# A change to a kernel

A Trainium2 kernel in Tile. Each change is traced through the code before it is run; then its result is given, and at the end why.

## The inputs

From the reference program:

~~~python
D_MODEL = 1024
BATCH = 1
SEQ = 256
DEPTH = 2
N_A_LAYERS = DEPTH // 2
N_B_LAYERS = DEPTH - N_A_LAYERS
A_HEADS = 8
A_HEAD_DIM = 128
A_WIDTH = A_HEADS * A_HEAD_DIM
A_CONV = 4
A_CHUNK = 64
B_HEADS = 16
B_GROUPS = 2
B_HPG = B_HEADS // B_GROUPS
B_HEAD_DIM = 64
B_WIDTH = B_HEADS * B_HEAD_DIM
N_BRANCH = 3
L_CMP = 32
CMP_STRIDE = 16
CMP_HIDDEN = 256
L_SLC = 64
N_SEL = 16
WINDOW = 512
Q_BLOCK = 64
NUM_BUCKETS = 32
MAX_DISTANCE = 128
EPS = 1e-6
NEG_INF = -1e30
SEL_BOOST = 1e9
CHUNK = 64
N_MIXERS = 2
N_SB_LAYERS = (DEPTH + 1) // 2
N_RG_LAYERS = DEPTH // 2
SB_HEADS = 16
SB_HEAD_DIM = D_MODEL // SB_HEADS
Q_BLOCK_2 = 128
RG_WIDTH = D_MODEL
RG_BLOCKS = 16
RG_BLOCK_DIM = RG_WIDTH // RG_BLOCKS
RG_CONV = 4
RG_C = 8.0
D_FF = 4 * D_MODEL
_drawn_inputs = setup_inputs
def setup_inputs(seed=0):
    out = dict(first_inputs(seed))
    for name, value in second_inputs(seed + 1).items():
        if name != "x":
            out[name + "_2"] = value
    return out
def setup_inputs(seed=0):
    import zlib
    import numpy as np
    out = dict(_drawn_inputs(seed))
    spreads = {}
    factors = {'rel_bias': 4.528,
     'ada_b': 2.994,
     'norm_g': 6.985,
     'a_onorm_g': 8.0,
     'kv_norm_g': 8.0,
     'cmp_pos_k': 8.0,
     'cmp_pos_v': 8.0,
     'cmp_k_w1': 4.197,
     'cmp_k_w2': 4.169,
     'norm_mix_2': 5.027,
     'norm_mlp_2': 3.659,
     'rg_conv_b_2': 5.342,
     'rg_b_a_2': 64.0,
     'rg_b_x_2': 49.05,
     'norm_final_2': 7.561}
    for name, (base, spread) in spreads.items():
        noise = np.random.default_rng([zlib.crc32(name.encode()), seed]).standard_normal(out[name].shape)
        drawn = base * np.exp(spread * noise) if base else spread * noise
        out[name] = __import__('jax').numpy.asarray(drawn.astype(out[name].dtype))
    for name, factor in factors.items():
        out[name] = (out[name] * factor).astype(out[name].dtype)
    return out
~~~

## The kernel

This version passes the check below. Parts that the changes do not touch are left out, as marked.

~~~python
import math
from contextlib import ExitStack
import numpy as np
import concourse.bass as bass
import concourse.tile as tile
from concourse import mybir
from concourse._compat import with_exitstack
F32 = mybir.dt.float32
F32R = mybir.dt.float32r
AF = mybir.ActivationFunctionType
OP = mybir.AluOpType
PSUM = bass.MemoryType.PSUM
DRAM = bass.MemoryType.DRAM
P = 128
T = 256
NB = 8
D = 1024
BIG = 1e30
EPS = 1e-6
NC = 15
_V = {}
def _vec_layout():
    at = 0
    for name, n in [
        ("ada_b0", 24), ("ada_b1", 24), ("norm_g0", 8), ("norm_g1", 8), ("kv_g", 8), ("final_g", 8),
        ("mix0", 8), ("mix1", 8), ("mlp0", 8), ("mlp1", 8), ("norm_final", 8), ("aconv", 96), ("rconv", 32),
        ("rconv_b", 8), ("rb_a", 8), ("rb_x", 8), ("lam", 8), ("onorm", 1), ("pos_k", 16), ("pos_v", 16),
        ("dt", 1), ("alog", 1),
    ]:
        _V[name] = (at, n)
        at += n
    return at
NV = _vec_layout()
_C = {}
def _const_layout():
    at = 0
    for name, n in [
        ("ident", 128), ("dmask", 128), ("lvl", 512), ("lv0", 32), ("bd32", 128), ("idp", 32), ("sel127", 128),
        ("flip", 128), ("rowmask", 1), ("sbmask", 384), ("lrev", 128),
    ]:
        _C[name] = (at, n)
        at += n
    return at
NCST = _const_layout()
def _consts():
    c = np.zeros((P, NCST), np.float32)
    def put(name, a):
        at, n = _C[name]
        c[:, at:at + n] = np.asarray(a, np.float32).reshape(P, n)
# ... lines 50 to 71 left out
def _bias_consts():
# ... lines 73 to 79 left out
    for k in range(384):
        if d[k] >= 0:
            c[b[k], k] = 1.0
        else:
            c[32:, k] = BIG
    return c
@with_exitstack
def block_kernel(ctx, tc, I, out, stop=None):
    nc = tc.nc
    pe, act, dve, pool, sync = nc.tensor, nc.scalar, nc.vector, nc.gpsimd, nc.sync
    cst = ctx.enter_context(tc.tile_pool(name="cst", bufs=1))
    wp = ctx.enter_context(tc.tile_pool(name="wp", bufs=4))
    xp = ctx.enter_context(tc.tile_pool(name="xp", bufs=2))
    sp = ctx.enter_context(tc.tile_pool(name="sp", bufs=2))
    psm = ctx.enter_context(tc.tile_pool(name="psm", bufs=2, space=PSUM))
    psd = ctx.enter_context(tc.tile_pool(name="psd", bufs=6, space=PSUM))
    dram = ctx.enter_context(tc.tile_pool(name="dram", bufs=1, space=DRAM))
    vec = cst.tile([P, NV], F32, name="vec")
    sync.dma_start(vec, I["vecs"])
    cc = cst.tile([P, NCST - 512], F32, name="cc")
    ones = cst.tile([P, P], F32, name="ones")
    pool.memset(ones, 1.0)
    def V(name, i=None):
        at, n = _V[name]
        return vec[:, at:at + n] if i is None else vec[:, at + i:at + i + 1]
    def C(name, a=0, n=None):
        at, m = _C[name]
        return cc[:, at + a:at + (m if n is None else a + n)]
    ident = C("ident")
    def bank():
        return psd.tile([P, 512], F32, name="bk")
    def load(name, u, p=None):
        raw = p.tile([P, D], F32, name="raw") if p else wp.tile([P, D], F32, name="raw", bufs=6)
        sync.dma_start(raw, I[name][u])
        return raw
    def split_w(raw_u, eng=None, p=wp):
        b = 4
        H = p.tile([P, 1024], F32R, name="wH", bufs=b)
        L = p.tile([P, 1024], F32R, name="wL", bufs=b)
        act.activation(H, raw_u, AF.Copy)
        (eng or dve).tensor_tensor(L, raw_u, H, OP.subtract)
        return H, L
    def units(name, us, on_pool=lambda u: False, ahead=1, raw=(), first=()):
        yield from first[:-ahead]
        q = list(first[-ahead:])
        for i, u in enumerate(us):
            q.append(split_w(raw[i] if i < len(raw) else load(name, u), pool if on_pool(u) else dve))
            if len(q) > ahead:
                yield q.pop(0)
        yield from q
    PE_ORDER = {mybir.EngineType.PE}
    early = []
    def ahead_of(name=None, us=()):
        if name:
            early.append([split_w(load(name, u), pool, wx) for u in us])
    clock = [0.0]
    queue = []
    def start(gen, wait=0.0):
        queue.append([clock[0] + wait, gen])
    def later(wait, cost, fn):
        def gen():
            fn()
            yield cost, None
        start(gen(), wait)
    def spend(cost):
        clock[0] += cost
        while queue:
            e = min(queue, key=lambda e: e[0])
            if e[0] > clock[0]:
                break
            cost, wait = next(e[1], (0.0, None))
            clock[0] += cost
            if wait is None:
                queue.remove(e)
            else:
                e[0] = clock[0] + wait
    def drain():
        while queue:
            spend(0.1)
    def proj(ps, W, X):
        for k in range(NB):
            proj_k(ps, W, X, k)
            spend(0.327)
    def proj_many(pss, Ws, X):
        for k in range(NB):
            for ps, W in zip(pss, Ws):
                proj_k(ps, W, X, k)
    def proj_k(ps, W, X, k, fresh=True, last=True):
        h, l = [w[:, k * P:(k + 1) * P] for w in W]
        xH, xL = X[0][k], X[1][k]
        pe.matmul(ps, h, xH, start=fresh and k == 0, stop=False)
        pe.matmul(ps, h, xL, start=False, stop=False)
        pe.matmul(ps, l, xH, start=False, stop=last and k == NB - 1)
    def split_x(x, k, g=None, tag="x"):
        H = xp.tile([P, T], F32R, name=f"{tag}H{k}")
        L = xp.tile([P, T], F32R, name=f"{tag}L{k}")
        if g is None:
            act.activation(H, x, AF.Copy)
            dve.tensor_tensor(L, x, H, OP.subtract)
        else:
            act.activation(H, x, AF.Copy, scale=g)
            dve.scalar_tensor_tensor(L, x, g, H, OP.mult, OP.subtract)
        return H, L
    def split_all(xs, g=None, tag="x"):
        r = [split_x(x, k, None if g is None else g(k), tag) for k, x in enumerate(xs)]
        return [a for a, _ in r], [b for _, b in r]
    def add_split(X, x, k, g=None):
        for a, b in zip(X, split_x(x, k, g)):
            a.append(b)
    def proj_t(ps, Ws, X, t, nk, n, u0=0, pin=False):
        for u, (H, L) in enumerate(Ws):
            for i in range(nk):
                k = (u0 + u) * nk + i
                h, l = H[:, i * n:(i + 1) * n], L[:, i * n:(i + 1) * n]
                s = slice(t * P, (t + 1) * P)
                first = pe.matmul(ps, X[0][k][:, s], h, start=(k == 0), stop=False)
                if pin and u + i == 0:
                    tc.keep_in_program_order(first)
                pe.matmul(ps, X[1][k][:, s], h, start=False, stop=False)
                pe.matmul(ps, X[0][k][:, s], l, start=False, stop=(k == NB - 1))
    class OutProj:
        def __init__(self, name, n=NB, on_pool=lambda u: False):
            self.u, self.n, self.k = units(name, range(n), on_pool), n, 0
            self.acc = None
        def step(self, y):
            if self.acc is None:
                self.acc = [p.tile([P, 512], F32, name=m).rearrange("p (a t) -> p a t", a=2)
                            for p, m in ((psm, "mm"), (psm, "mm"), (psd, "bk"), (psd, "bk"))]
            H, L = next(self.u)
            yH, yL = y
            end = self.k == self.n - 1
            for n in range(NB):
                o = self.acc[n // 2][:, n % 2, :]
                s = slice(n * P, (n + 1) * P)
                pe.matmul(o, H[:, s], yH, start=self.k == 0 and n % 2 == 0, stop=False)
                pe.matmul(o, H[:, s], yL, start=False, stop=False)
                pe.matmul(o, L[:, s], yH, start=False, stop=end and n % 2 == 1)
                spend(0.327)
            self.k += 1
        def out(self, n):
            return self.acc[n // 2][:, n % 2, :]
    def rsqrt(y, x, tag):
        n = int(np.prod(x.shape[1:]))
        t = sp.tile([P, 2, 16], F32, name=tag + "n")
        hx, t = t[:x.shape[0], 0, :n], t[:x.shape[0], 1, :n]
        if len(x.shape) == 3:
            hx, t = [v.rearrange("p (a b) -> p a b", a=x.shape[1]) for v in (hx, t)]
        i32 = mybir.dt.int32
# ... lines 228 to 230 left out
        for _ in range(3):
            if n <= 2:
# ... lines 233 to 235 left out
                for i in range(n):
                    c = slice(i, i + 1)
                    dve.scalar_tensor_tensor(y[:, c], t[:, c], 1.5, y[:, c], OP.add, OP.mult)
            else:
                dve.tensor_tensor(t, y, y, OP.mult)
                dve.tensor_tensor(t, t, hx, OP.mult)
                dve.scalar_tensor_tensor(y, t, 1.5, y, OP.add, OP.mult)
    def row_of(ps, col):
        return pe.transpose(ps, col.to_broadcast([P, P]), ident)
    class Stats:
        def __init__(self, n=1):
            self.ps = bank()[:, 0:2 * n].rearrange("p (t n) -> p t n", t=2)
            self.acc = []
        def square(self, x, k, g=1.0):
            s = xp.tile([P, T], F32, name=f"h{k}", bufs=1)
            act.activation(s, x, AF.Square, scale=g)
            if k:
                pool.tensor_tensor(self.acc[-1], self.acc[-1], s, OP.add)
            else:
                self.acc.append(s)
        def squares(self, xs, g=None):
            for k, x in enumerate(xs):
                self.square(x, k, g(k) if g else 1.0)
        def add(self, x, k):
            s = xp.tile([P, T], F32, name=f"h{k}", bufs=1)
            act.activation(s, x, AF.Square)
            for t in range(2):
                pe.matmul(self.ps[:, t, :], s[:, t * P:(t + 1) * P], ones[:, 0:1], start=k == 0 and t == 0, stop=k == NB - 1 and t == 1)
        def sums(self):
            for i, sq in enumerate(self.acc):
                for t in range(2):
                    pe.matmul(self.ps[:, t, i:i + 1], sq[:, t * P:(t + 1) * P], ones[:, 0:1], start=True, stop=True)
        def rstd_cols(self, tag):
            ms = sp.tile([P, 2], F32, name="ms")
            dve.tensor_scalar(ms, self.ps[:, :, 0], 1.0 / D, EPS, OP.mult, OP.add)
            rc = sp.tile([P, 2], F32, name=tag + "c")
            rsqrt(rc, ms, "ms")
            return rc
        def rstd(self, tag):
            rc = self.rstd_cols(tag)
            return rows_of(rc, tag), rc
    def rows_of(rc, tag):
        ps = psd.tile([P, T], F32, name="bk")
        for t in range(2):
            tc.keep_in_program_order(row_of(ps[:, t * P:(t + 1) * P], rc[:, t:t + 1]))
        r = sp.tile([P, T], F32, name=tag)
        act.activation(r, ps, AF.Copy)
        return r
    def lockstep(lanes, n=1):
        for _ in range(n):
            for l in list(lanes):
                if next(l, 1) == 1:
                    lanes.remove(l)
    def finish(xs):
        for k in range(NB):
            sync.dma_start(out[:, k, :], xs[k])
    def table(name):
        tc.keep_in_program_order(act.preload_act_table_set(name))
    table("natural_log_exp_and_others")
    crow = wp.tile([P, D], F32, name="raw", bufs=6)
    sync.dma_start(crow, I["c"].partition_broadcast(P))
    sil = cst.tile([P, D], F32, name="sil")
# ... lines 298 to 300 left out
    mods = [cst.tile([P, 24], F32, name=f"mod{l}") for l in range(2)]
    def ada(l, u, p=None):
        raw = load("ada", 24 * l + u, p)
        dve.tensor_tensor_reduce(out=raw, in0=raw, in1=sil, scale=1.0, scalar=V(f"ada_b{l}", u), op0=OP.mult, op1=OP.add,
                                 accum_out=mods[l][:, u:u + 1])
    def scale_(l, k):
        return mods[l][:, 2 * k:2 * k + 1]
    def shift_(l, k):
        return mods[l][:, 2 * k + 1:2 * k + 2]
    def gate_(l, k):
        return mods[l][:, 16 + k:17 + k]
    with ExitStack() as ph:
        ph.enter_context(tc.manual_schedule(engines={mybir.EngineType.PE, mybir.EngineType.SP}))
        dp = ph.enter_context(tc.tile_pool(name="dp", bufs=1))
        gs = dp.tile([P, NB], F32, name="gs")
        gb = dp.tile([P, NB], F32, name="gb")
        wba = dp.tile([P, NB, 64], F32, name="wba")
        with tc.tile_pool(name="ap", bufs=7) as ap:
            sync.dma_start(cc[:, 0:P], I["consts"][:, 0:P])
            x = []
            xa = xp.tile([P, NB, T], F32, name="r", bufs=1)
# ... lines 322 to 326 left out
            X = [], []
            for k in range(NB):
# ... lines 329 to 338 left out
                if k in (1, 2, 3):
                    for i in range(2):
                        u = len(w0)
                        w0.append(split_w(load("a_in", u), pool if i else dve, ap if u > 1 else wp))
                hk = xp.tile([P, T], F32, name=f"h{k}", bufs=1)
                pool.tensor_tensor(hk, x[k], rs, OP.mult)
                dve.scalar_tensor_tensor(gs[:, k:k + 1], scale_(0, k), 1.0, V("norm_g0", k), OP.add, OP.mult)
                act.activation(hk, hk, AF.Identity, bias=shift_(0, k), scale=gs[:, k:k + 1])
                add_split(X, hk, k)
                h.append(hk)
                if k == 3:
                    sync.dma_start(wba, I["w_ba"])
                for j in range(4) if k == 3 else [k] if k > 3 else []:
                    for i in range(6):
                        proj_k(ps0[i], w0[i], X, j, fresh=i % 2 == 0, last=i % 2 == 1)
                    pe.matmul(ba, wba[:, j, :], h[j], start=(j == 0), stop=(j == NB - 1))
            sync.dma_start(cc[:, P:], I["consts"][:, P:NCST - 512])
        order = list(range(24, 26)) + list(range(6, 24)) + list(range(26, 32))
        wu = units("a_in", order, on_pool=lambda u: True, raw=[load("a_in", u) for u in order[:6]])
        dq = ph.enter_context(tc.tile_pool(name="dq", bufs=2))
        coef = dp.tile([64, 1], F32, name="coef")
        lg = dp.tile([64, T], F32, name="lg")
        t1 = dp.tile([64, T], F32, name="lgt")
# ... lines 362 to 375 left out
        gcd = dram.tile([8, T], F32, name="gcd")
        sync.dma_start(gcd, lg[ar, :])
        E = dp.tile([P, 8, 2, P], F32, name="E")
        sync.dma_start(E, bass.AP(tensor=gcd[:].tensor, offset=gcd[:].offset, ap=[[0, P], [T, 8], [1, T]]))
        cb = dp.tile([P, 2, 64], F32, name="cb")
        gc = cb[:, :, 32:40]
        ngc = dp.tile([P, 2, 8], F32, name="ngc")
        eg = dp.tile([P, 8], F32, name="eg")
        egl = dp.tile([P, 8], F32, name="egl")
        fac = dp.tile([P, 2, 4, 2, 2], F32, name="fac")
        beta = dp.tile([P, 2, 8], F32, name="beta")
        pool.memset(fac, 128.0 ** -0.5)
        def decay():
            pcb = psd.tile([P, 2, 64], F32, name="bk")
# ... lines 390 to 398 left out
            pgl = psd.tile([P, 8], F32, name="bk")
# ... lines 400 to 404 left out
        awc = dp.tile([P, 96], F32, name="awc")
        dve.tensor_scalar(awc, V("aconv"), 0.5, None, OP.mult)
        ong = dp.tile([P, 1], F32, name="ong")
        dve.tensor_scalar(ong, V("onorm"), 0.5, None, OP.mult)
        qkv = {}
        oh = dp.tile([P, 4, 4], F32, name="oh")
        pool.memset(oh, 0.0)
        for i in range(4):
            pool.memset(oh[:, i, i:i + 1], 1.0)
        prow = {}
        def qkv_block(pr, i):
# ... lines 416 to 418 left out
            else:
                ps = psm.tile([P, T], F32, name="mm")
                proj(ps, next(wu), X)
            y = dq.tile([P, T], F32, name="cv", bufs=3)
            w = [awc[:, b + 24 * t:b + 24 * t + 1] for t in range(4)]
# ... lines 424 to 426 left out
            f = dq.tile([P, T], F32, name=f"qkv{i}", bufs=4 if i in (2, 3) else 2)
# ... lines 428 to 431 left out
            if i < 4:
                sq = dq.tile([P, T], F32, name="sq", bufs=3)
                act.activation(sq, f, AF.Square)
                def sums():
                    if i == 0:
                        prow[pr] = bank()
                    pe.matmul(prow[pr][0:4, 0:T], oh[:, i], sq, start=i == 0, stop=i == 3)
                    if i == 3:
                        start(prepare(pr, pr % 2), 0.5)
                later(4.5 if pr else 8.0, 0.43, sums)
        lv = C("lvl").rearrange("p (n b t) -> p n b t", n=4, b=4)
        bd32 = C("bd32").rearrange("p (b t) -> p b t", b=4)
        idp = C("idp")
        hc = [(h2, c) for h2 in range(2) for c in range(2)]
        def prepare(pr, lane):
# ... lines 447 to 449 left out
            col = dq.tile([P, 4, 2, 4], F32, name=f"col{lane}")
            rr, rf, xs = col[:, 0], col[:, 1], col[:, 2]
            nr = dq.tile([P, T], F32, name="sq", bufs=3)[0:4]
# ... lines 453 to 463 left out
            with tc.issue_after(last.ins):
                for d in hd:
                    pool.tensor_tensor(E[:, d], E[:, d], dm, OP.add)
                    for c in range(2):
                        act.activation(E[:, d, c], E[:, d, c], AF.Exp, bias=ngc[:, c, d:d + 1])
            yield 0.1, 3.5
            ma = dq.tile([P, 2, 2, 2, P], F32, name=f"ma{lane}")
            kq = dq.tile([P, 2, 2, 2, P], F32, name="kq", bufs=1)
# ... lines 472 to 481 left out
            rv = dq.tile([P, 2, 3, P], F32, name=f"rv{lane}")
# ... lines 483 to 498 left out
            q1 = dq.tile([P, 2, P], F32, name=f"q1{lane}")
# ... lines 500 to 503 left out
        def four(a):
            return a.unsqueeze(1).to_broadcast([P, 4, 32])
        def delta(pr, lane):
# ... lines 507 to 509 left out
            mb = dq.tile([P, 4, P], F32, name=f"mb{lane}", bufs=1)
            dve.tensor_tensor(mb, ma[:, :, :, 0, :].rearrange("p h c t -> p (h c) t"),
                              C("bd32").unsqueeze(1).to_broadcast([P, 4, P]), OP.mult)
            uc = dq.tile([P, 2, 4, 32], F32, name=f"qs{lane}", bufs=1)
# ... lines 514 to 520 left out
            for n in range(1, 5):
# ... lines 522 to 524 left out
                z = dq.tile([P, 4, 4, 32], F32, name=f"z{lane}", bufs=1)
# ... lines 526 to 535 left out
            pz = bank()[:, 0:P].rearrange("p (n t) -> p n t", n=4)
            for i, (h2, c) in enumerate(hc):
                for e, o in zip(ev, od):
                    pe.matmul(pz[o, i], ma[e, h2, c, 0, o], uc[e, 1, i], start=True, stop=True)
            z = dq.tile([P, 4, 64], F32, name=f"vn0{lane}", bufs=1)[:, :, 0:32]
            for o in od:
                act.activation(z[o], pz[o], AF.Copy)
            u = dq.tile([P, 4, P], F32, name=f"mb{lane}", bufs=1)
            ti = dq.tile([P, 4, 64], F32, name=f"S{lane}", bufs=1)[0:64]
# ... lines 545 to 558 left out
            pw = bank()[:, 0:T].rearrange("p (n t) -> p n t", n=4)
            for i, (h2, c) in enumerate(hc):
                pe.matmul(pw[64:128, i], ma[0:64, h2, c, 0, 64:128], ti[:, i], start=True, stop=True)
            w = dq.tile([P, 4, 64], F32, name=f"qs{lane}", bufs=1)
# ... lines 563 to 571 left out
            vn0 = dq.tile([P, 2, P], F32, name=f"vn0{lane}", bufs=1)
# ... lines 573 to 577 left out
            S = dq.tile([P, 2, P], F32, name=f"S{lane}", bufs=1)
# ... lines 579 to 585 left out
            r1 = dq.tile([P, 2, P], F32, name=f"z{lane}", bufs=1)
# ... lines 587 to 592 left out
            qs = dq.tile([P, 2, P], F32, name=f"qs{lane}", bufs=1)
# ... lines 594 to 599 left out
            vn1 = dq.tile([P, 2, P], F32, name=f"S{lane}", bufs=1)
# ... lines 601 to 607 left out
            o = dq.tile([P, 2, 3, P], F32, name=f"rv{lane}")[:, :, 0:2]
            ss = dq.tile([P, 2, 2, 2], F32, name=f"ss{lane}")
            act.activation(o[:, 0], po[:, 0], AF.Copy)
            dve.tensor_tensor(o[:, 1], po[:, 1], qs, OP.add)
            for c in range(2):
                for h2 in range(2):
                    act.activation(sp.tile([P, T], F32, name="sq")[:, 0:P], o[:, c, h2, :], AF.Square, accum_out=ss[:, 0, c, h2:h2 + 1])
# ... lines 615 to 626 left out
            oT = dq.tile([P, 2, T], F32, name=f"ma{lane}")
# ... lines 628 to 631 left out
        def z_block(hd):
            ps = psm.tile([P, T], F32, name="mm")
            proj(ps, next(wu), X)
            e = xp.tile([P, T], F32, name=f"h{hd}", bufs=1)
            act.activation(e, ps, AF.Tanh, scale=0.5)
            dve.scalar_tensor_tensor(e, e, 1.0, ps, OP.add, OP.mult)
            return e
        sz = []
        for pr in range(4):
            for i in range(6):
                qkv_block(pr, i)
                if pr == 0 and i < 2:
                    sz.append(z_block(i))
            if pr < 2:
                start(delta(pr, pr % 2))
        ys = []
        op = OutProj("a_out", on_pool=lambda u: True)
        def y_split():
            hd = len(ys)
            if hd < len(sz) and o_all[hd // 2] is not None:
                y = dq.tile([P, T], F32, name="cv", bufs=3)
                dve.tensor_tensor(y, o_all[hd // 2][:, hd % 2, :], sz[hd], OP.mult)
                ys.append(split_x(y, hd, ong))
        for hd in range(2, 8):
            sz.append(z_block(hd))
            y_split()
        for hd in range(8):
            while len(ys) <= hd:
                spend(0.1)
                y_split()
# ... lines 662 to 669 left out
        S = [], []
# ... lines 671 to 676 left out
    with ExitStack() as ph:
        np_ = ph.enter_context(tc.tile_pool(name="np", bufs=1))
        cs = ExitStack()
        cp = cs.enter_context(tc.tile_pool(name="cp", bufs=1))
        bc = cp.tile([48, 384], F32, name="bc")
        sync.dma_start(bc[0:32], I["bias_c"][0:32])
        rbm = cp.tile([16, 384], F32, name="rbm")
        sync.dma_start(rbm, I["bias_c"][32:48])
        rb = cp.tile([32, 16], F32, name="rb")
# ... lines 686 to 689 left out
        bd = dram.tile([16, 384], F32, name="bd")
        sync.dma_start(bd, rbm)
        Bn = np_.tile([P, 16, T], F32, name="Bn")
        for a in range(0, 16, 4):
            src = bd[a:a + 4, :]
            sync.dma_start(Bn[:, a:a + 4, :], bass.AP(tensor=src.tensor, offset=src.offset,
                                                      ap=[[1, P], [384, 4], [1, T]]))
        ku = units("kv_b", range(4), on_pool=lambda u: True)
        kps = [bank()[:, 0:T] for _ in range(4)]
        for i in (0, 2):
            proj_many(kps[i:i + 2], [next(ku), next(ku)], S)
            if i == 0:
                st.sums()
# ... lines 703 to 706 left out
        VV = np_.tile([P, 2, T], F32, name="VV")
        vu = list(units("kv_v", range(2), on_pool=lambda u: True))
        vps = [psm.tile([P, T], F32, name="mm") for _ in range(2)]
        rs, rc = st.rstd("rs")
        for t in range(2):
            proj_t(vps[t], vu, S, t, 4, T, pin=True)
        gs = np_.tile([P, NB], F32, name="gs")
        h = []
        X = [], []
        for k in range(NB):
            hk = xp.tile([P, T], F32, name=f"h{k}", bufs=1)
# ... lines 718 to 720 left out
            add_split(X, hk, k)
            h.append(hk)
        for t in range(2):
            act.activation(VV[:, t, :], vps[t], AF.Copy, scale=rc[:, t:t + 1])
        KK = cp.tile([P, 2, T], F32, name="KK")
# ... lines 726 to 728 left out
        def stack_k(x, name):
            H = [np_.tile(list(x.shape), F32R, name=f"{name}{g}") for g in range(2)]
            L = np_.tile(list(x.shape), F32R, name=f"{name}L")
            for g in range(2):
                act.activation(H[g][half[g]], x[half[g]], AF.Copy)
                act.activation(H[g][half[1 - g]], x[half[g]], AF.Copy)
                dve.tensor_tensor(L[half[g]], x[half[g]], H[g][half[g]], OP.subtract)
            return H, L
        def score(ps, q, g, k):
            pe.matmul(ps, q, k[0], start=True, stop=False)
            pe.matmul(ps, q[half[g]], k[1], start=False, stop=True)
        KH, KL = stack_k(KK, "KK")
        tk = [cp.tile([P, 2, T], F32, name=f"tk{i}") for i in range(2)]
        for i in range(2):
            for g in range(2):
                r = slice(64 * g, 64 * g + 64)
                dve.tensor_tensor(tk[i][0:64, g, :], kps[i][r], rs[r], OP.mult)
                dve.tensor_tensor(tk[i][64:128, g, 0:T - 1], kps[i][r, 1:], rs[r, 1:], OP.mult)
        kc = cp.tile([P, 16], F32, name="kc")
        pool.memset(kc, 0.0)
        vc = np_.tile([16, P], F32, name="vc")
        w2 = np_.tile([P, 2, 2, 64], F32, name="w2")
        sync.dma_start(w2, I["cmp_w2"])
        def compress(i):
            blk = cp.tile([P, 16, 2, 16], F32, name="blk", bufs=2)
            pool.memset(blk, 0.0)
            for g in range(2):
                tv = tk[i][:, g, :].rearrange("p (c i w) -> p i c w", i=8, w=2)
                for a in range(2):
                    pos = V("pos_v" if i else "pos_k")[:, 8 * a:8 * a + 8]
                    pool.tensor_tensor(blk[:, 8 * a:8 * a + 8, g, 0:NC], tv[:, :, a:a + NC, 0],
                                       pos.unsqueeze(2).to_broadcast([P, 8, NC]), OP.add)
            blk = blk.rearrange("p m g c -> p m (g c)")
            b2 = cp.tile([P, 16, 2, 32], F32R, name="b2", bufs=2)
            act.activation(b2[:, :, 0], blk, AF.Copy)
            dve.tensor_tensor(b2[:, :, 1], blk, b2[:, :, 0], OP.subtract)
            ps = bank()[0:64, 0:T]
            for u, (H, L) in enumerate(units("cmp_w1", range(4 * i, 4 * i + 4), on_pool=lambda u: u%2==0)):
                for m in range(4):
                    c = slice(m * T, m * T + T)
                    def high(**k):
                        pe.matmul(ps, b2[:, 4 * u + m].rearrange("p a c -> p (a c)"), H[:, c], **k)
                    if u + m == 0:
                        high(start=True, stop=False)
                    pe.matmul(ps[0:32], b2[:, 4 * u + m, 0], L[:, c], start=False, stop=False)
                    if u + m > 0:
                        high(start=False, stop=u + m == 6)
                yield 0.86, 3.0
            hd = cp.tile([32, T], F32, name="hd", bufs=2)
            act.activation(hd, ps[32:64], AF.Copy)
            dve.tensor_tensor(hd, hd, ps[0:32], OP.add)
            ht = cp.tile([32, T], F32, name="ht", bufs=2)
            act.activation(ht, hd, AF.Tanh, scale=0.5)
            dve.scalar_tensor_tensor(ht, ht, 1.0, hd, OP.add, OP.mult)
            yield 0.0, 2.2
            pht = bank().rearrange("p (a t) -> p a t", a=2)
            for hh in range(2):
                pe.transpose(pht[:, hh, 0:32], ht[:, hh * P:hh * P + P], ident[0:32, 0:32])
            hs = cp.tile([P, 2, 32], F32, name="hs", bufs=2)
            act.activation(hs, pht[:, :, 0:32], AF.Copy)
            yield 0.2, 0.6
            pc = bank()
            for g in range(2):
                for hh in range(2):
                    b = hs[:, hh, g * 16:g * 16 + NC]
                    if i == 0:
                        pe.matmul(pc[64 * g:64 * g + 64, 0:NC], w2[:, 0, hh, :], b, start=(hh == 0), stop=(hh == 1))
                    else:
                        pe.matmul(pc[0:NC, 64 * g:64 * g + 64], b, w2[:, 1, hh, :], start=(hh == 0), stop=(hh == 1))
            if i == 0:
                act.activation(kc[:, 0:NC], pc[:, 0:NC], AF.Copy, scale=0.5)
                kcs.extend(stack_k(kc, "kc"))
            else:
                act.activation(vc[0:NC], pc[0:NC, 0:P], AF.Copy, scale=0.5)
            yield 0.9, None
        wg = cp.tile([P, NB, 48], F32, name="wg")
        sync.dma_start(wg, I["w_gate"])
        G = np_.tile([P, 2, 3, 16], F32, name="G")
        def gates():
            pg = bank()
            for t in range(2):
                for k in range(NB):
                    pe.matmul(pg[:, 48 * t:48 * t + 48], h[k][:, t * P:(t + 1) * P], wg[:, k, :],
                              start=(k == 0), stop=(k == NB - 1))
            gr = cp.tile([P, 96], F32, name="gr")
            act.activation(gr, pg[:, 0:96], AF.Copy)
            yield 3.4, 0.6
            pg = bank()
            pe.matmul(pg[:, 0:96], C("flip"), gr, start=True, stop=True)
            act.activation(G.rearrange("p t b h -> p (t b h)"), pg[:, 0:96], AF.Tanh, scale=0.5)
            dve.tensor_scalar(G, G, 1.0, 0.25, OP.add, OP.mult)
            dve.tensor_scalar(G[:, 0, 0, :], G[:, 0, 0, :], C("rowmask"), None, OP.mult)
            yield 0.2, None
        kcs = []
        seq = [0, 1, 2, 3]
        for j in range(NB):
            seq.extend(range(8 + 3 * j, 11 + 3 * j))
            if j < 4:
                seq.append(4 + j)
        bu = units("b_in", seq, ahead=1, on_pool=lambda u: False)
        q = []
        def query():
            j = len(q)
            ps = psm.tile([P, T], F32, name="mm")
            proj(ps, next(bu), X)
            qj = [np_.tile([P, T], F32R, name=f"q{j}{g}") for g in range(2)]
            for g in range(2):
                a, b, c = [v.rearrange("p (t x) -> p t x", t=2) for v in (qj[g][half[g]], qj[g][half[1 - g]], ps[half[g]])]
                act.activation(a, c[:, :, ::-1], AF.Copy, scale=-0.125)
                dve.scalar_tensor_tensor(b, c[:, :, ::-1], -0.125, a, OP.mult, OP.subtract)
            q.append(qj)
        ph.enter_context(tc.manual_schedule(engines=PE_ORDER))
        start(compress(0), 2.0)
        for j in range(4):
            query()
            if j == 1:
                start(compress(1), 2.0)
            if j == 2:
                start(gates(), 0.0)
        drain()
        cs.close()
        nq = ph.enter_context(tc.tile_pool(name="nq", bufs=2))
        y_all = [None] * NB
        flip = C("flip")
        def heads(j):
            N0 = nq.tile([P, 2, 288], F32, name="N0")
            N1 = nq.tile([P, 2, 512], F32, name="N1")
            st = nq.tile([P, 2, 2, 2, 3], F32, name="st")
            mn, sm = st[:, 0], st[:, 1]
            Pv = []
            for g in range(2):
                hd = 8 * g + j
# ... lines 861 to 866 left out
                B = Bn[:, hd, :]
# ... lines 868 to 872 left out
                ]
                Pv.append(pv)
                for t in range(2):
                    for b in range(3):
# ... lines 877 to 886 left out
            for g in range(2):
                for t in range(2):
                    for b in range(3):
                        n = Pv[g][t][b][0]
                        (dve if t else pool).tensor_scalar(n, n, sm[:, g, t, b:b + 1], None, OP.mult)
            yield 1.1, 9
            pts = []
            for g in range(2):
                pt = nq.tile([P, 2, 384], F32, name="pt")
                pc_ = nq.tile([16, T], F32, name="pc")
                for b in range(2):
# ... lines 898 to 903 left out
                    if b == 0:
                        act.activation(pt[:, b, :], tb[:, 0:384], AF.Copy)
                    else:
                        dve.tensor_copy(pt[:, b, :], tb[:, 0:384])
                    act.activation(pc_[0:n, b * P:b * P + P], tb[0:n, 384:512], AF.Copy)
                pts.append((pt, pc_))
                yield 0.9, 0.8
            oA, oB = bank().rearrange("p (a t) -> p a t", a=2), bank()
            for g in range(2):
                r = slice(64 * g, 64 * g + 64)
                pt, pc_ = pts[g]
                for b in range(2):
                    v0, v1 = VV[:, 0, b * P + 64 * g:b * P + 64 * g + 64], VV[:, 1, b * P + 64 * g:b * P + 64 * g + 64]
                    pe.matmul(oA[r, b, 0:P], v0, pt[:, b, 0:P], start=True, stop=True)
                    pe.matmul(oA[r, b, P:T], v0, pt[:, b, P:T], start=True, stop=False)
                    pe.matmul(oA[r, b, P:T], v1, pt[:, b, T:], start=False, stop=True)
                pe.matmul(oB[r, 0:P], vc[0:7, r], pc_[0:7, 0:P], start=True, stop=True)
                pe.matmul(oB[r, P:T], vc[0:NC, r], pc_[0:NC, P:T], start=True, stop=True)
                if g == 0:
                    yield 1.1, 0.6
            y = nq.tile([P, T], F32, name="y")
            t1 = nq.tile([P, T], F32, name="yt")
            dve.tensor_tensor(y, oA[:, 0, :], sz[j][1], OP.mult)
            dve.tensor_tensor(t1, oA[:, 1, :], sz[j][2], OP.mult)
            pool.tensor_tensor(y, y, t1, OP.add)
            dve.tensor_tensor(t1, oB[:, 0:T], sz[j][0], OP.mult)
            pool.tensor_tensor(y, y, t1, OP.add)
            y_all[j] = split_x(y, j)
            yield 1.1, None
        sz = []
        for j in range(NB):
            start(heads(j))
            zz = []
            for b in range(3):
                ps = psm.tile([P, T], F32, name="mm")
                proj(ps, next(bu), X)
                e = nq.tile([P, T], F32, name=f"sz{b}")
                act.activation(e, ps, AF.Tanh, scale=0.5)
                dve.scalar_tensor_tensor(e, e, 1.0, ps, OP.add, OP.mult)
                zz.append(e)
                if b == 2:
                    sz.append(zz)
            if j < 4:
                query()
            ada(1, 16 + j)
        op = OutProj("b_out")
        while op.k < 8:
            while y_all[op.k] is None:
                spend(0.1)
            op.step(y_all[op.k])
        drain()
        st = Stats(2)
        fg = np_.tile([P, NB], F32, name="fg")
        dve.tensor_tensor(fg, V("final_g"), V("mix0"), OP.mult)
        S = [], []
        for k in range(NB):
            dve.scalar_tensor_tensor(x[k], op.out(k), gate_(1, k), x[k], OP.mult, OP.add)
            add_split(S, x[k], k, fg[:, k:k + 1])
            st.square(x[k], k)
        st.squares(x, lambda k: V("final_g", k))
    if stop == "B":
        return finish(x)
    wx = ctx.enter_context(tc.tile_pool(name="wx", bufs=4))
    with ExitStack() as ph:
        np_ = ph.enter_context(tc.tile_pool(name="bp", bufs=1))
        nq = ph.enter_context(tc.tile_pool(name="bq", bufs=2))
        cm = np_.tile([P, 512], F32, name="cm")
        sync.dma_start(cm, I["consts"][:, NCST - 512:])
        sbmask, lrev = cm[:, 0:384], cm[:, 384:]
        VV = np_.tile([P, 2, D], F32, name="VV")
        vps = []
        for c in range(2):
            ps = [bank() if c else psm.tile([P, 512], F32, name="mm") for _ in range(2)]
            for u, W in enumerate(units("sb_v", range(4 * c, 4 * c + 4))):
                for t in range(2):
                    proj_t(ps[t], [W], S, t, 2, 512, u)
            vps.append(ps)
            if c == 0:
                st.sums()
        nn = sp.tile([P, 4, 2], F32, name="nn")
# ... lines 984 to 999 left out
        y_all = [None] * NB
        su = units("sb_qk", range(16))
        table("natural_log_exp_and_others")
        sp8 = cst.tile([P, 2, NB], F32, name="sp8")
# ... lines 1004 to 1009 left out
        def sb_heads(j, q, k):
            zm = nq.tile([P, 2, 384], F32, name="zm")
            sf = nq.tile([P, 2, 384], F32, name="sf")
# ... lines 1013 to 1024 left out
            for g in range(2):
                rb_ = bank()
                pe.matmul(rb_[:, 0:384], lrev, sf[:, g, :], start=True, stop=False)
                pe.matmul(rb_[:, P:T], ones, sf[:, g, T:], start=False, stop=True)
                dve.tensor_tensor(zm[:, g, :], zm[:, g, :], rb_[:, 0:384], OP.subtract)
            act.activation(zm, zm, AF.Exp)
            yield
            ob = bank()
            for g in range(2):
# ... lines 1034 to 1036 left out
                pe.matmul(ob[r, 0:P], v0, zm[:, g, 0:P], start=True, stop=True)
                pe.matmul(ob[r, P:T], v0, zm[:, g, P:T], start=True, stop=False)
                pe.matmul(ob[r, P:T], v1, zm[:, g, T:], start=False, stop=True)
            y_all[j] = split_x(ob[:, 0:T], j)
        lanes = []
        for j in range(NB):
            qk = []
            for i in range(2):
                ps = psm.tile([P, T], F32, name="mm")
                proj(ps, next(su), S)
                f = nq.tile([P, T], F32, name=f"qk{i}", bufs=3)
                dve.scalar_tensor_tensor(f, ps, 1.0 if i else 0.125, rs, OP.mult, OP.mult)
                qk.append(f)
                lockstep(lanes, 1)
            lanes.append(sb_heads(j, *qk))
        ahead_of("mlp1_0", range(4))
        op = OutProj("sb_o")
# ... lines 1054 to 1060 left out
        S = [], []
# ... lines 1062 to 1067 left out
    def mlp(l, S, st, g_next, *then):
        nf = 32
        with tc.tile_pool(name=f"mp{l}", bufs=2) as mp, tc.manual_schedule(engines=PE_ORDER):
            w1u = units(f"mlp1_{l}", range(4, nf), first=early.pop())
            ps = [bank()[:, 0:T] for _ in range(3)]
            proj_many(ps, [next(w1u) for _ in range(3)], S)
            st.sums()
            rc = st.rstd_cols("rs")
            ps.append(bank()[:, 0:T])
            proj(ps[3], next(w1u), S)
            r = rows_of(rc, "rs")
            op = OutProj(f"mlp2_{l}", nf)
            us = []
            def square(ps):
                re = mp.tile([P, T], F32, name="re")
                u = mp.tile([P, T], F32, name="u")
                dve.tensor_tensor(re, ps, r, OP.mult)
                dve.scalar_tensor_tensor(u, re, 0.0, re, OP.max, OP.mult)
                uH = mp.tile([P, T], F32R, name="uH", bufs=6)
                uL = mp.tile([P, T], F32R, name="uL", bufs=6)
                act.activation(uH, u, AF.Copy)
                dve.tensor_tensor(uL, u, uH, OP.subtract)
                us.append((uH, uL))
            for f in range(4, nf):
                p = bank()[:, 0:T]
                proj(p, next(w1u), S)
                if f == 4:
                    for q in ps:
                        square(q)
                op.step(us.pop(0))
                square(p)
                if f == nf - 6:
                    ahead_of(*then)
            for u in us:
                op.step(u)
            st = Stats()
            S = [], []
            for k in range(NB):
                dve.tensor_tensor(x[k], op.out(k), x[k], OP.add)
                if g_next:
                    add_split(S, x[k], k, V(g_next, k))
                else:
                    st.add(x[k], k)
            if g_next:
# ... lines 1112 to 1116 left out
    with ExitStack() as ph:
        np_ = ph.enter_context(tc.tile_pool(name="rp", bufs=1))
        nq = ph.enter_context(tc.tile_pool(name="rq", bufs=2))
        bdw = [np_.tile([P, NB, P], F32, name=f"bd{i}") for i in range(2)]
        for i in range(2):
            sync.dma_start(bdw[i], I["rg_bd"][i])
        hb = np_.tile([P, 2, NB], F32, name="hb")
        dve.tensor_scalar(hb[:, 0], V("rb_a"), 0.5, None, OP.mult)
        dve.tensor_scalar(hb[:, 1], V("rb_x"), 0.5, None, OP.mult)
        ph.enter_context(tc.manual_schedule(engines=PE_ORDER))
        ru = units("rg_in", list(range(9, 16, 2)) + list(range(0, 16, 2)), on_pool=lambda u: u != 9, first=early.pop())
        first = [bank()[:, 0:T] for _ in range(3)]
        proj_many(first, [next(ru) for _ in range(3)], S)
        st.sums()
        rc = st.rstd_cols("rs")
        first.append(bank()[:, 0:T])
        proj(first[3], next(ru), S)
        rs = rows_of(rc, "rs")
        bt, y_all = [None] * NB, [None] * NB
        def evacuate(ps):
            xr = nq.tile([P, T], F32, name="xr", bufs=6)
            dve.tensor_tensor(xr, ps, rs, OP.mult)
            return xr
        def recurrent(k, xr, wait):
            at = _V["rconv"][0] + k
            w = [vec[:, at + 8 * t:at + 8 * t + 1] for t in range(4)]
            xc = nq.tile([P, T], F32, name="xc", bufs=4)
# ... lines 1144 to 1146 left out
            def gates():
                pr = bank().rearrange("p (a t) -> p a t", a=2)
                ri = nq.tile([P, 2, T], F32, name="ri")
                for a in range(2):
                    pe.matmul(pr[:, a, :], bdw[a][:, k, :], xc, start=True, stop=True)
                for a in range(2):
                    act.activation(ri[:, a, :], pr[:, a, :], AF.Tanh, bias=hb[:, a, k:k + 1], scale=0.5)
                wv = nq.tile([P, T], F32, name="wv")
                a_ = np_.tile([P, T], F32, name=f"a{k}")
                dve.tensor_scalar(wv, ri[:, 0, :], 1.0, sp8[:, 1, k:k + 1], OP.add, OP.mult)
                act.activation(a_, wv, AF.Exp, scale=-1.0)
                act.activation(wv, wv, AF.Tanh)
                m_ = np_.tile([P, T], F32, name=f"m{k}")
                last[0] = act.activation(m_, a_, AF.Square)
                dve.scalar_tensor_tensor(m_, m_, 1.0, wv, OP.add, OP.mult)
                b_ = np_.tile([P, T], F32, name=f"b{k}")
                dve.scalar_tensor_tensor(b_, ri[:, 1, :], 1.0, xc, OP.add, OP.mult)
                bt[k] = a_, m_, b_
            later(wait, 0.87, gates)
        def scan(k):
            a_, m_, b_ = bt[k]
            with tc.issue_after(last[0].ins):
                last[0] = act.activation(m_, m_, AF.Sqrt, scale=0.0625)
            dve.tensor_tensor(b_, b_, m_, OP.mult)
            dve.tensor_tensor_scan(b_, a_, b_, 0.0, OP.mult, OP.add)
        def gelu(k, u):
            t1 = nq.tile([P, T], F32, name="t1")
            act.activation(t1, u, AF.Square)
            dve.tensor_scalar(t1, t1, 0.044715, 1.0, OP.mult, OP.add)
            dve.tensor_tensor(t1, t1, u, OP.mult)
            with tc.issue_after(last[0].ins):
                act.activation(t1, t1, AF.Tanh, scale=math.sqrt(2.0 / math.pi))
            dve.scalar_tensor_tensor(u, t1, 1.0, u, OP.add, OP.mult)
            b_ = bt[k][2]
            dve.tensor_tensor(u, b_, u, OP.mult)
            y_all[k] = split_x(u, k)
        last = [None]
        xrs = [evacuate(p) for p in first]
        for k in range(4, NB):
            ps = psm.tile([P, T], F32, name="mm")
            proj(ps, next(ru), S)
            xrs.append(evacuate(ps))
            for i in (2 * k - 8, 2 * k - 7):
                recurrent(i, xrs[i], 4.5)
        ahead_of("mlp1_1", range(4))
        us = []
        op = OutProj("rg_o")
        for k in range(NB):
            ps = psm.tile([P, T], F32, name="mm")
            proj(ps, next(ru), S)
            us.append(evacuate(ps))
            if k == 3:
                drain()
                for i in range(NB):
                    scan(i)
                for i in range(k):
                    gelu(i, us[i])
            if k >= 3:
                gelu(k, us[k])
        for k in range(NB):
            op.step(y_all[k])
        st = Stats()
        S = [], []
# ... lines 1210 to 1221 left out
    for k in range(NB):
        (pool if k in (3, 7) else dve).tensor_tensor(x[k], x[k], rs, OP.mult)
    for k in range(0, NB, 2):
        (act if k % 4 else sync).dma_start(out[:, k:k + 2, :], xa[:, k:k + 2, :])
def _pack_b(w):
    k, n = w.shape
    return w.reshape(k // P, P, n // P, P).transpose(2, 1, 0, 3).reshape(n // P, P, k)
def _fm(v):
    return np.asarray(v).reshape(-1, P).T
def pack(inp):
    g = {k: np.asarray(v) for k, v in inp.items()}
    A = {}
    A["x"] = g["x"][0].T.reshape(NB, P, T).transpose(1, 0, 2)
    vecs = np.zeros((P, NV), np.float32)
    def put(name, a):
        at, n = _V[name]
        vecs[:a.shape[0], at:at + n] = a
    for l in range(2):
        put(f"ada_b{l}", _fm(g["ada_b"][l])[:, [x for k in range(NB) for x in (8 + k, k)] + list(range(16, 24))])
        put(f"norm_g{l}", _fm(g["norm_g"][l]))
        put(f"mix{l}", _fm(g["norm_mix_2"][l]))
# ... lines 1243 to 1263 left out
    A["bias_c"] = _bias_consts()
    order = [x for k in range(NB) for x in (8 + k, k)] + list(range(16, 24))
    cols = np.concatenate([np.arange(P * x, P * x + P) for x in order])
    A["ada"] = g["ada_w"][:, :, cols].transpose(0, 2, 1).reshape(48, P, D)
# ... lines 1268 to 1277 left out
    def pack_t(w, kb):
        n = D // kb
        w = w.reshape(NB // kb, kb, P, w.shape[1] // n, n).transpose(3, 0, 2, 1, 4)
        return w.reshape(-1, P, D)
    w = g["kv_w"]
    col = lambda i: w[:, i * P:(i + 1) * P]
    A["kv_b"] = _pack_b(np.concatenate([col(0), col(1), col(2), col(4)], 1))
    A["kv_v"] = pack_t(np.concatenate([col(3), col(5)], 1), 4)
# ... lines 1286 to 1293 left out
    blk = lambda i, j: qz[i][:, j * P:(j + 1) * P]
# ... lines 1295 to 1305 left out
        for hd in range(16):
# ... lines 1307 to 1314 left out
def kernel(**inputs):
    import concourse.bacc as bacc
    from concourse.bass_utils import run_bass_kernel_spmd
    arrays = pack(inputs)
    nc = bacc.Bacc("TRN2", target_bir_lowering=False, num_devices=1)
    I = {k: nc.dram_tensor(k, a.shape, mybir.dt.from_np(a.dtype), kind="ExternalInput").ap() for k, a in arrays.items()}
    out = nc.dram_tensor("out", (P, NB, T), F32, kind="ExternalOutput").ap()
    with tile.TileContext(nc, schedule_with_timeline_sim=True) as tc:
        block_kernel(tc, I, out)
    r = run_bass_kernel_spmd(nc, [arrays], core_ids=[0])
    y = r.results[0]["out"]
    return np.ascontiguousarray(y.transpose(1, 0, 2).reshape(D, T).T).reshape(1, T, D)
~~~

## The check

Each version is built for the chip and then run in the instruction-level simulator with its race detector on. The run must end, and the outputs must be finite and agree with the reference within bounds. A version can fail by a data race, a semaphore race, a deadlock, NaN or inf, wrong values, a read of memory that it has not written, or a refusal by the build. The simulator fills memory that was never written with NaN and refuses most reads of bytes that still belong to an earlier tile. Tile gives a tile its slot at its first write; tiles of one tag take their slots in the order in which the code first writes them, while other ready work may be reordered; a deadlock over slots is found when the kernel is built.

## Change 1, to the kernel above

~~~diff
--- before.py
+++ after.py
@@ -112,18 +112,17 @@
         raw = p.tile([P, D], F32, name="raw") if p else wp.tile([P, D], F32, name="raw", bufs=6)
         sync.dma_start(raw, I[name][u])
         return raw
-    def split_w(raw_u, eng=None, p=wp):
-        b = 4
+    def split_w(raw_u, eng=None, p=wp, b=4):
         H = p.tile([P, 1024], F32R, name="wH", bufs=b)
         L = p.tile([P, 1024], F32R, name="wL", bufs=b)
         act.activation(H, raw_u, AF.Copy)
         (eng or dve).tensor_tensor(L, raw_u, H, OP.subtract)
         return H, L
-    def units(name, us, on_pool=lambda u: False, ahead=1, raw=(), first=()):
+    def units(name, us, on_pool=lambda u: False, ahead=1, raw=(), first=(), **k):
         yield from first[:-ahead]
         q = list(first[-ahead:])
         for i, u in enumerate(us):
-            q.append(split_w(raw[i] if i < len(raw) else load(name, u), pool if on_pool(u) else dve))
+            q.append(split_w(raw[i] if i < len(raw) else load(name, u), pool if on_pool(u) else dve, **k))
             if len(q) > ahead:
                 yield q.pop(0)
         yield from q
@@ -750,7 +749,7 @@
         w2 = np_.tile([P, 2, 2, 64], F32, name="w2")
         sync.dma_start(w2, I["cmp_w2"])
         def compress(i):
-            blk = cp.tile([P, 16, 2, 16], F32, name="blk", bufs=2)
+            blk = cp.tile([P, 16, 2, 16], F32, name="blk")
             pool.memset(blk, 0.0)
             for g in range(2):
                 tv = tk[i][:, g, :].rearrange("p (c i w) -> p i c w", i=8, w=2)
@@ -759,11 +758,11 @@
                     pool.tensor_tensor(blk[:, 8 * a:8 * a + 8, g, 0:NC], tv[:, :, a:a + NC, 0],
                                        pos.unsqueeze(2).to_broadcast([P, 8, NC]), OP.add)
             blk = blk.rearrange("p m g c -> p m (g c)")
-            b2 = cp.tile([P, 16, 2, 32], F32R, name="b2", bufs=2)
+            b2 = cp.tile([P, 16, 2, 32], F32R, name=f"b2")
             act.activation(b2[:, :, 0], blk, AF.Copy)
             dve.tensor_tensor(b2[:, :, 1], blk, b2[:, :, 0], OP.subtract)
             ps = bank()[0:64, 0:T]
-            for u, (H, L) in enumerate(units("cmp_w1", range(4 * i, 4 * i + 4), on_pool=lambda u: u%2==0)):
+            for u, (H, L) in enumerate(units("cmp_w1", range(4 * i, 4 * i + 4), on_pool=lambda u: u%2==0, ahead=2, p=cp, b=3)):
                 for m in range(4):
                     c = slice(m * T, m * T + T)
                     def high(**k):
@@ -773,18 +772,18 @@
                     pe.matmul(ps[0:32], b2[:, 4 * u + m, 0], L[:, c], start=False, stop=False)
                     if u + m > 0:
                         high(start=False, stop=u + m == 6)
-                yield 0.86, 3.0
-            hd = cp.tile([32, T], F32, name="hd", bufs=2)
+                yield 0.86, 2.0
+            hd = cp.tile([32, T], F32, name="hd")
             act.activation(hd, ps[32:64], AF.Copy)
             dve.tensor_tensor(hd, hd, ps[0:32], OP.add)
-            ht = cp.tile([32, T], F32, name="ht", bufs=2)
+            ht = cp.tile([32, T], F32, name="ht")
             act.activation(ht, hd, AF.Tanh, scale=0.5)
             dve.scalar_tensor_tensor(ht, ht, 1.0, hd, OP.add, OP.mult)
             yield 0.0, 2.2
             pht = bank().rearrange("p (a t) -> p a t", a=2)
             for hh in range(2):
                 pe.transpose(pht[:, hh, 0:32], ht[:, hh * P:hh * P + P], ident[0:32, 0:32])
-            hs = cp.tile([P, 2, 32], F32, name="hs", bufs=2)
+            hs = cp.tile([P, 2, 32], F32, name="hs")
             act.activation(hs, pht[:, :, 0:32], AF.Copy)
             yield 0.2, 0.6
             pc = bank()
@@ -820,11 +819,11 @@
             dve.tensor_scalar(G[:, 0, 0, :], G[:, 0, 0, :], C("rowmask"), None, OP.mult)
             yield 0.2, None
         kcs = []
-        seq = [0, 1, 2, 3]
+        seq = list(range(5))
         for j in range(NB):
             seq.extend(range(8 + 3 * j, 11 + 3 * j))
-            if j < 4:
-                seq.append(4 + j)
+            if j < 3:
+                seq.append(5 + j)
         bu = units("b_in", seq, ahead=1, on_pool=lambda u: False)
         q = []
         def query():
@@ -838,11 +837,11 @@
                 dve.scalar_tensor_tensor(b, c[:, :, ::-1], -0.125, a, OP.mult, OP.subtract)
             q.append(qj)
         ph.enter_context(tc.manual_schedule(engines=PE_ORDER))
-        start(compress(0), 2.0)
-        for j in range(4):
+        start(compress(0), 2)
+        for j in range(5):
             query()
             if j == 1:
-                start(compress(1), 2.0)
+                start(compress(1))
             if j == 2:
                 start(gates(), 0.0)
         drain()
@@ -943,7 +942,7 @@
                 zz.append(e)
                 if b == 2:
                     sz.append(zz)
-            if j < 4:
+            if j < 3:
                 query()
             ada(1, 16 + j)
         op = OutProj("b_out")
~~~

### Trace

1. The diff, hunk by hunk.
- `split_w` takes `b=4` as a parameter. It sets the `bufs` of tags `wH` and `wL`, 4096 B per partition per slot.
- `units` forwards `**k` to `split_w`.
- `blk` goes from two slots to the default of pool `cp`, opened with `bufs=1`.
- `b2` loses `bufs=2`. Its name `f"b2"` has no placeholder.
- The `cmp_w1` units use `ahead=2, p=cp, b=3`, so `wH` and `wL` live in `cp` with three slots each.
- The weight-step wait falls from 3.0 to 2.0. `hd`, `ht` and `hs` drop to one slot.
- `seq` begins with five query units, and the in-loop appends become `5 + j` for j < 3.
- The first loop makes five queries. `start(compress(1))` has wait 0.
- The later `query()` runs for j < 3.

2. Does the keyword forwarding bind correctly? `units(..., ahead=2, p=cp, b=3)` leaves `k = {p: cp, b: 3}`, and `split_w(raw, engine, p=cp, b=3)` gives `eng` positionally. All other callers pass no extras and keep `wp` and 4. The inner `high(**k)` has its own dictionary. `first` is empty, so `first[:-2]` is empty. The binding is sound.

3. Do the `b_in` units match their uses? `seq` is 0..4, then 8,9,10,5, then 11,12,13,6, then 14,15,16,7, then triples to 31. Five queries take 0..4. Trip j=0 of the head loop takes three gate units and then `query()` takes 5; j=1 ends on 6, j=2 on 7, and j=3..7 take only triples. That is 8 queries and 24 gates out of 32 units. `heads(j)` is started when `q` has at least 5 entries, and one entry is added per trip until there are 8, so `q[j]` always exists.

4. How do the two `compress` generators interleave? Take the clock as 0 at `start(compress(0), 2)`. Each query calls `spend(0.327)` eight times. In query 0 the seventh spend reaches 2.289, past 2.0, so `compress(0)` runs to its first yield. It writes `blk` and `b2`, splits w0, w1, w2 (the queue exceeds `ahead=2` at the third), and issues the u=0 matmuls. The yield `0.86, 2.0` sets the clock to 3.149 and the next due time to 5.149. The eighth spend gives 3.476.

5. Query 1: spends give 3.803, 4.130, 4.457, 4.784, 5.111, 5.438. The sixth passes 5.149: `compress(0)` splits w3 and issues u=1. The clock is 6.298 and the next due time 8.298. Two more spends give 6.952. Now `j == 1` holds, and `start(compress(1))` enters the queue as due at 6.952.

6. Query 2: the first spend gives 7.279. `min(queue)` picks `compress(1)` at 6.952, because `compress(0)` is due at 8.298. So `compress(1)` issues its first part while `compress(0)` still owes u=2 and u=3. The PE program order is therefore: c0 u=0, c0 u=1, c1 u=0, then c0 u=2 after 8.298.

7. Does the weight ring stand this order? The three slots of `wH` hold w2 and w3, still unread, and w1's slot frees after c0 u=1. The tile w4 for c1 u=0 takes that slot. w5 and w6 must wait until slots come free, but c1 u=0 reads only w4. The matmuls of c0 u=2 and u=3 lie between c1 u=0 and c1 u=1 or later, depending on the clock. After c1 u=0 the clock is 8.139 with c1 due at 10.139; the next spend, 8.466, runs c0 u=2 and frees w2. So the weights alone give no cycle at this point.

8. Does `b2` stand it? `b2 = cp.tile([P, 16, 2, 32], F32R, name=f"b2")` gives both generators one tag with one slot. The second `b2` gets its slot at its first write, `act.activation(b2[:, :, 0], blk, AF.Copy)`, and only after all accessors of the first `b2` have finished. Those include `pe.matmul(ps[0:32], b2[:, 4 * u + m, 0], ...)` for u=2 and u=3 of `compress(0)`. By step 6 those matmuls stand behind c1 u=0 on PE.

9. Can PE run them earlier? `ph.enter_context(tc.manual_schedule(engines=PE_ORDER))` is entered before `start(compress(0), 2)` and fixes PE to program order. The Trainium skill's page "TensorE: Matmul & The Clock Gate" also states that only weight loads are pulled ahead while MATMULs stay in program order. So c1 u=0 waits for the second `b2`; that waits for the release of the first; that waits for c0 u=2 and u=3; these wait behind c1 u=0. The cycle is closed.

10. Could the clock differ enough to avoid it? Only differences matter, so the origin falls out. `compress(0)` issues u=3 no sooner than 2 + 3·2.86 = 10.58, while `compress(1)` is queued at 6.952 after two queries. Leftover generators of the first phase could alter this only with several units of cost. The printed loop there spends until every head's `o_all` is ready; the lines after it are left out.

11. `blk`: the second `memset` waits for the Copy and the subtract that fill the first `b2`. Neither depends on the later matmuls, so that single slot is harmless. `hd`, `ht` and `hs` of `compress(0)` are read by short chains issued after its own steps, and they come after the cycle anyway.

12. Space: `cp` gains 24 KiB for `wH` and `wL`, and loses 2 KiB of `blk`, 4 KiB of `b2`, 1 KiB each of `hd` and `ht`, and 256 B of `hs`, net about 15.75 KiB. The total cannot be formed, since lines that make tiles are left out. No operand changes engine or memory; the subtract on `pool` or `dve` reads SBUF only.

13. Forecast: the one-slot `b2`, shared by two overlapping generators under a fixed PE order, cannot be scheduled, whatever the other engines do. The build would find the slots deadlocked before any value is computed. Space is only a possible fault; the `seq` change is consistent.

Verdict before the run: it deadlocks (chance of passing: 5 in 100).

### Result

The version deadlocked.

~~~text
DeadlockException: Deadlock detected!
Tile b2_3502 (needed by I-3503, InstActivation from kernel.py::762) is waiting for a slot of tag 'b2' (without tag= or offset=, a tile's tag is its name) of pool 'cp' (bufs=1); all of that tag's slots are held by b2_3396.
Tile wH_3514 (needed by I-3516, InstActivation from kernel.py::118) is waiting for a slot of tag 'wH' (without tag= or offset=, a tile's tag is its name) of pool 'cp' (bufs=3); all of that tag's slots are held by wH_3414, wH_3462, wH_3508.
Tile wH_3753 (needed by I-3755, InstActivation from kernel.py::118) is waiting for a slot of tag 'wH' (without tag= or offset=, a tile's tag is its name) of pool 'wp' (bufs=4); all of that tag's slots are held by wH_3438, wH_3489, wH_3592, wH_3680.
Tile raw_3916 (needed by I-3917, InstDMACopy from kernel.py::113) is waiting for a slot of tag 'raw' (without tag= or offset=, a tile's tag is its name) of pool 'wp' (bufs=6); all of that tag's slots are held by raw_3512, raw_3518, raw_3552, raw_3751, raw_3848, raw_3882.
If the tiles on a line above must be live at the same time, raise bufs= for their tag or give some of them another tag.
  line 1321, in kernel: with tile.TileContext(nc, schedule_with_timeline_sim=True) as tc:
~~~

## Trying a fix

Step 9 already found this cycle. In the message, `b2_3502`, needed by I-3503 at line 762, waits for the single slot of tag `b2` in pool `cp`, held by `b2_3396`. The two generators need separate `b2` storage; naming the tile by `i` supplies it.

~~~diff
--- before.py
+++ after.py
@@ -759,5 +759,5 @@
                                        pos.unsqueeze(2).to_broadcast([P, 8, NC]), OP.add)
             blk = blk.rearrange("p m g c -> p m (g c)")
-            b2 = cp.tile([P, 16, 2, 32], F32R, name=f"b2")
+            b2 = cp.tile([P, 16, 2, 32], F32R, name=f"b2{i}")
             act.activation(b2[:, :, 0], blk, AF.Copy)
             dve.tensor_tensor(b2[:, :, 1], blk, b2[:, :, 0], OP.subtract)
~~~

Each generator then writes its own tile, so c1 u=0 no longer waits for c0 u=2 and u=3. The three weight slots suffice: w4 takes the slot of w1, and the reads after it free slots for w5 and w6. The new tag costs 4 KiB, which makes the growth of `cp` 19.75 KiB over the passing version. Left-out tiles keep the space total unknown, so space is the main risk. Chance of passing: 87 in 100.

The patched version was refused by the build.

~~~text
ValueError: Not enough space for pool "cp" with 47.25 kb per partition, max_allocated=0 in MemoryType.SB. There was 44 kb per partition left
  Pool allocated at kernel.py:679
  line 1322, in kernel: block_kernel(tc, I, out)
~~~

### A second try, on top of the first

The deadlock is gone from the report, and the space limit that it hid now shows. The second `b2` tag is 4 KiB, so pool `cp` asks for 47.25 KiB where 44 KiB is left; with one `b2` it asked for 43.25. The change set this off by giving `cp` 24 KiB of weight slots. A repair that keeps both `b2` tiles and all three weight slots has to free at least 3.25 KiB. `KK` is last read by `stack_k(KK, "KK")`, before the first `blk`, and both take 2 KiB. `rbm` is last read in print by `sync.dma_start(bd, rbm)`, before `wg`, and both take 1.5 KiB. Giving each pair one tag frees 3.5 KiB without tying the two generators together any further.

~~~diff
--- before.py
+++ after.py
@@ -750,5 +750,5 @@
         sync.dma_start(w2, I["cmp_w2"])
         def compress(i):
-            blk = cp.tile([P, 16, 2, 16], F32, name="blk")
+            blk = cp.tile([P, 16, 2, 16], F32, name="KK")
             pool.memset(blk, 0.0)
             for g in range(2):
@@ -801,5 +801,5 @@
                 act.activation(vc[0:NC], pc[0:NC, 0:P], AF.Copy, scale=0.5)
             yield 0.9, None
-        wg = cp.tile([P, NB, 48], F32, name="wg")
+        wg = cp.tile([P, NB, 48], F32, name="rbm")
         sync.dma_start(wg, I["w_gate"])
         G = np_.tile([P, 2, 3, 16], F32, name="G")
~~~

The pool should need 43.75 KiB against 44. The first `blk` waits only for the copies and subtracts in `stack_k`, and `wg` waits for the transfer into `bd`; neither waits on later PE work, so no new cycle arises. The remaining risks are a left-out line that reads `rbm` later, which is unlikely, and a slot cycle that the build reached only after the space test. Chance of passing: 88 in 100.

The patched version passed the check.

The run confirms the two `b2` tags together with the two shared tags; it was not run on a chip. The patch cures the fault and keeps the early start and all three weight slots. It gives up the single-slot saving on `b2`. "the space limit that it hid" is false: one `b2` fitted, and the first patch's 4 KiB exceeded the limit. That `rbm` has no later reader was partly a guess at left-out lines.

## Why change 1 failed

The rule comes from the code and the first message: a one-slot tag cannot serve two generators whose uses of it interleave on an engine in fixed order. In the passing kernel `bufs=2` on `b2` protected the overlap; `blk` did not need its second slot for this, as step 11 shows.

The second rule is one of space: without `offset=`, tiles of different tags in a pool add up even when their lives do not meet. With the weight slots in `cp`, the second `b2` did not fit; it fitted once two pairs of tiles whose lives follow one another shared a tag.

On a chip. The build stops while the instructions are being ordered, so no program exists and nothing reaches a chip.

The trace in hindsight. Steps 8 and 9 decided it, resting on the clock in steps 4 to 6, which recounts: 7 · 0.327 = 2.289, then 3.149, 5.438, 6.298, 6.952 and 7.279. Step 7's finding that the weights give no cycle agrees with the patched version, which keeps three slots and passes. Step 10's 10.58 is right; its remark on leftover generators rested partly on left-out lines, and the result settles that they did not avert the cycle. Step 12's net 15.75 KiB is right. Its open doubt about space is answered for `cp`: one `b2` makes 43.25 KiB, which fits in the 44 KiB left, and two make 47.25, which do not. The `seq` reordering of step 3 passes in the patched version too.

To carry over. When a change cuts to one slot a tag that two generators write, or moves the start of a generator that writes such a tag, run the issue clock by hand. Check that on the engine held in program order the first generator's last read of the tile comes before the second's first use of its own. Before giving a slot back, add up the pool.
